# A change to a kernel

A Trainium2 kernel in Tile. Each change is traced through the code before it is run; then its result is given, and at the end why.

## The inputs

From the reference program:

~~~python
D_MODEL = 1024
BATCH = 1
SEQ = 128
DEPTH = 2
DEC_BATCH = 1
DEC_SEQ = 512
PAST_LEN = 128
GRID_W = 64
ROPE_BASE = 10000.0
QB = 128
CONV_W = 256
CONV_K = 3
DIFF_HEADS = 4
DIFF_DK = 32
DIFF_DV = 2 * DIFF_DK
DIFF_WIDTH = DIFF_HEADS * DIFF_DV
DIFF_QK_COLS = DIFF_HEADS * 2 * DIFF_DK
DIFF_SCALE = DIFF_DK ** -0.5
MLA_HEADS = 8
MLA_Q_RANK = 384
MLA_KV_RANK = 256
MLA_NOPE = 64
MLA_ROPE = 32
MLA_V = 64
MLA_QK = MLA_NOPE + MLA_ROPE
MLA_WIDTH = MLA_HEADS * MLA_V
MLA_SCALE = MLA_QK ** -0.5
MIX_WIDTH = CONV_W + DIFF_WIDTH + MLA_WIDTH
IN_SIZES = (CONV_W, CONV_W, CONV_W, DIFF_QK_COLS, DIFF_QK_COLS, DIFF_WIDTH, MLA_Q_RANK, MLA_KV_RANK, MLA_ROPE)
IN_COLS = 3 * CONV_W + 2 * DIFF_QK_COLS + DIFF_WIDTH + MLA_Q_RANK + MLA_KV_RANK + MLA_ROPE
D_FF = ((8 * D_MODEL // 3 + 255) // 256) * 256
DEEPNORM_ALPHA = (2 * DEPTH) ** 0.25
DEEPNORM_BETA = (8 * DEPTH) ** -0.25
kernel_name = "hybrid_diffusion_trunk_ctx_prefix_step"
~~~

The reference program's inputs, by name, type and shape:

~~~text
x_prompt: float32 [1, 128, 1024]
x_sample: float32 [1, 512, 1024]
cache_diff_k: float32 [1, 2, 4, 2, 128, 32]
cache_diff_v: float32 [1, 2, 4, 128, 64]
cache_mla_ckv: float32 [1, 2, 128, 256]
cache_mla_kpe: float32 [1, 2, 128, 32]
c: float32 [1, 1024]
c_ctx: float32 [1024]
w_ada: float32 [2, 1024, 6144]
b_ada: float32 [2, 6144]
w_in: float32 [2, 1024, 2208]
conv_w: float32 [2, 3, 256]
lam_q1: float32 [2, 32]
lam_k1: float32 [2, 32]
lam_q2: float32 [2, 32]
lam_k2: float32 [2, 32]
diff_norm_w: float32 [2, 64]
q_norm_w: float32 [2, 384]
w_uq: float32 [2, 384, 768]
kv_norm_w: float32 [2, 256]
w_ukv: float32 [2, 256, 1024]
w_out: float32 [2, 1024, 1024]
ln1_g: float32 [2, 1024]
ln1_b: float32 [2, 1024]
w_ff1: float32 [2, 1024, 2816]
w_ff3: float32 [2, 1024, 2816]
w_ff2: float32 [2, 2816, 1024]
ln2_g: float32 [2, 1024]
ln2_b: float32 [2, 1024]
~~~

## The kernel

This version passes the check below. Parts that the changes do not touch are left out, as marked.

~~~python
import math
from contextlib import ExitStack, nullcontext
import numpy as np
import concourse.bass as bass
import concourse.tile as tile
from concourse import mybir
F32 = mybir.dt.float32
F32R = mybir.dt.float32r
I32 = mybir.dt.int32
AF = mybir.ActivationFunctionType
ALU = mybir.AluOpType
AX = mybir.AxisListType
PSUM = bass.MemoryType.PSUM
DRAM = bass.MemoryType.DRAM
D = 1024
NK = 8
DEPTH = 2
T = 640
GRID_W = 64
DFF = 2816
ALPHA = (2 * DEPTH) ** 0.25
DIFF_SCALE = 32 ** -0.5
MLA_SCALE = 96 ** -0.5
PARTS = ((0, 8), (8, 15), (15, 22))
SKEW = 4
SECOND = ((4, 11, 12, 12, 14, 15, 16, 19, 19, 20), (3, 12, 12, 14, 14, 17, 17, 17, 18, 25))
NEXT_FF = (7, 12, 12, 13, 14, 15, 16, 16, 16, 16)
NEXT_IN = (7, 12, 12, 13, 14, 15, 16, 16, 16, 16)
LAST = (6, 10, 18, 30)
LAST_POOL = {"A": ((0, 1), (1, 1)), "B": ((0, 0),)}
TC = dict(schedule_with_timeline_sim=True)
NRAW = 4
TMP = (1, 3)
SQD = ()
RMS = ((1, 1), (3, 2))
AVTR = True
SCORE_AT = "dq1"
ATT_ANY = False
ROPE_V = "ek"
DEFER = (0, 0, 0)
COPIES = "va"
SPLIT_POOL = ("y3", "y4", "y7")
W_POOL = False
FIRST = ((0, 1), (1, 2), (3, 2), (5, 2), (7, 1))
PUMP = (3, 3, 3, 3, 4, 4)
MODV = True
PIN = 2
ENDS = 6
ACV = 2
TABLE = True
OUTR = 3
OUTI = 4
ADV = 0
HOLD = 2
LOADS = (29, 37, 43, 52)
SIDE = ((34, 37), (37, 40, 43), (36, 40), (47, 50, 56), (44, 47), (49, 51), (51, 54), (60, 62))
ADA_N = 12
ADA_IN = 1
ADA_PE = 6
ADA_OUT = 2
ADA_FF = 2
ADA_FF2 = 1
ADA_LAG = 3
LAG = 4
STEPS = {"dv": (1, 2, 1, 1, 1), "ckv0": (0, 1), "ckv1": (0, 2), "ac1": (0, 2), "ab1": (0, 2), "cq0": (0, 2), "cq1": (0, 1), "dk1": (0, 0), "dq1": (0, 0)}
PAT = "PPPt"
PATC = "Pc"
CKS = 30
NP = 6
JOBS = "k0 k1 k2 k3 v0 v1 v2 v3 v4 e0 v5 e1 q0 q1 q2 q3".split()
JSTEPS = ((0, 1), (0, 1), (0, 1), (3, 0), (0, 1), (1, 0), (0, 0), (0, 0), (0, 1), (0, 2), (0, 0), (0, 0), (0, 1), (0, 0), (2, 1), (1, 0))
ASM = (9, 15)
WIN = (("ax0", 0), ("ac0", 512), ("ab0", 256), ("ax1", 128), ("dk0", 1024), ("dq0", 768), ("dk1", 1152),
       ("dq1", 896), ("dv", 0), ("ckv0", 1920), ("ckv1", 2048), ("ac1", 640), ("ab1", 384),
# ... lines 75 to 80 left out
NCOLS = _n
REG = {"A": (0, 384), "B": (384, 640)}
TILES = {"A": (0, 1, 2), "B": (3, 4)}
def lat(x):
    x = x[:, 0:640]
    return bass.AP(tensor=x.tensor, offset=x.offset, ap=[list(x.ap[0]), [384, 2], [1, 256]])
def two(x):
    return x.rearrange("p (a b) -> p a b", a=2)
class Weights:
    def __init__(self, nc, stg, wu, nstg, nwu):
        self.nc, self.stg, self.wu = nc, stg, wu
        self.items, self.tiles, self.units = [], {}, {}
        self.i_dma = self.i_split = self.i_get = 0
        self.behind = self.first = self.tc = None
        self.lo_pool = False
        self.stg_free, self.wu_free = nstg, nwu
    def add(self, key, src):
        self.items.append((key, src, src.shape[1]))
    def pump(self, n=1 << 30):
        nc = self.nc
        n = min(n, len(self.items))
        while True:
            moved = False
            if self.i_dma < n and self.stg_free > 0:
                key, src, ncol = self.items[self.i_dma]
                t = self.stg.tile([128, 1024], F32, tag="stg", name="stg")
                self.last = nc.sync.dma_start(t[:, :ncol], src).ins
                self.tiles[self.i_dma] = t
                self.i_dma += 1
                self.stg_free -= 1
                moved = True
            if self.i_split < self.i_dma and self.wu_free > 0:
                i = self.i_split
                ncol = self.items[i][2]
                t = self.tiles.pop(i)
                u = self.wu.tile([128, 2, 1024], F32R, tag="wu", name="wu")
                with self.tc.issue_after(self.first) if self.first else nullcontext():
                    nc.scalar.copy(u[:, 0, :ncol], t[:, :ncol])
                with self.tc.issue_after(self.behind) if self.behind else nullcontext():
                    (nc.gpsimd if self.lo_pool else nc.vector).tensor_sub(u[:, 1, :ncol], t[:, :ncol],
                                                                          u[:, 0, :ncol].bitcast(F32))
# ... lines 122 to 128 left out
    def get(self, key):
        i = self.i_get
        assert self.items[i][0] == key, (self.items[i][0], key)
        self.pump()
        self.i_get += 1
        return self.units.pop(i)
    def done(self):
        self.wu_free += 1
        self.pump()
class Region:
    def __init__(self, ps, c0):
        self.ps, self.c0 = ps, c0
    def __getitem__(self, i):
        return self.ps[:, i[1].start - self.c0:i[1].stop - self.c0]
class Raw:
    def __init__(self, nc, pool, n, nfirst, first):
        self.nc, self.pool, self.n, self.nfirst, self.first = nc, pool, n, nfirst, first
        self.items, self.tiles = [], []
        self.i = 0
    def pump(self, n=None):
        while self.items and len(self.tiles) < (n or self.n):
            key, src = self.items.pop(0)
            if self.i < self.nfirst:
                t = self.first()
            else:
                t = self.pool.tile([128, 512], F32, tag="raw", name="rawt")
            dst = t[:, 0:512]
            self.nc.sync.dma_start(dst if len(src.shape) == 2 else dst.rearrange("p (b c) -> p b c", b=src.shape[1]), src)
            self.tiles.append((key, t))
            self.i += 1
    def get(self, key):
        self.pump()
        k, t = self.tiles.pop(0)
        assert k == key, (k, key)
        return t
class Trunk:
    def __init__(self, ctx, tc, a, o):
# ... lines 166 to 168 left out
        self.const = ent(tc.tile_pool(name="const", bufs=1))
        self.misc = ent(tc.tile_pool(name="misc", bufs=1))
        self.sm = ent(tc.tile_pool(name="sm", bufs=8))
        stg = ent(tc.tile_pool(name="stg", bufs=3))
        wu = ent(tc.tile_pool(name="wu", bufs=4))
        self.stgp, self.wup = stg, wu
        self.ckp = ent(tc.tile_pool(name="ck", bufs=5))
        self.tp = ent(tc.tile_pool(name="t", bufs=31))
        self.ps = ent(tc.tile_pool(name="ps", bufs=1, space=PSUM))
        self.pm_cm = None
        self.dr = ent(tc.tile_pool(name="dr", bufs=1, space=DRAM))
        self.W = Weights(nc, stg, wu, 3, 4)
        self.W.tc = tc
        self.R = Raw(nc, ent(tc.tile_pool(name="raw", bufs=NRAW)), 2, 32, lambda: self.t(name="raw0"))
# ... lines 183 to 190 left out
    def t(self, dt=F32, name="tt", n=T):
        return self.tp.tile([128, n], dt, tag="t", name=name)
    def tmp(self, name, i):
        if i in TMP:
            return self.ckp.tile([128, 768], F32, tag="ck", name=name)
        return self.t(name=name)
    def stage(self, kind):
        if self.pm_cm:
            self.pm_cm.__exit__(None, None, None)
        self.pm_cm = self.tc.tile_pool(name="pm", bufs=1, space=PSUM, reuse_waits="tile")
        self.pm = self.pm_cm.__enter__()
        self.kind = kind
    def mm(self, score=False):
        if self.kind == "any":
            return self.pm.tile([128, 1024], F32, tag="mm", name="mm", bufs=3)
        extra = score and self.kind == "score"
        return self.pm.tile([128, 1024], F32, tag="sc" if extra else "mm", name="mm", bufs=1 if extra else 2)
    def tr(self, av=False):
        if self.kind == "tr" and (av or not AVTR):
            self.ntr += 1
            if AVTR or self.ntr % 3:
                return self.pm.tile([128, 512], F32, tag="tr", name="trx", bufs=2)
        return self.ps.tile([128, 512], F32, tag="tr", name="tr", bufs=1)
    def ac(self):
        return self.ps.tile([128, 512], F32, tag="ac", name="ac", bufs=1)
    def col(self, name, l, k, n=1):
        r, nk = COLS[name]
        return self.cols[:, r + l * nk + k:r + l * nk + k + n]
    def small(self, n, name):
        return self.sm.tile([128, n], F32, tag=f"s{n}", name=name)
    def copy(self, out, in_):
        self.acts += 1
        if COPIES[self.acts % len(COPIES)] == "a":
            self.nc.scalar.copy(out, in_)
        else:
            self.nc.vector.tensor_copy(out, in_)
    def move(self, out, in_):
        self.nc.sync.dma_start(out.bitcast(F32), in_.bitcast(F32))
    def advance(self, n=1):
        for _ in range(n):
            if self.ln and self.ln[0][0]:
                self.ln[0][0].pop(0)()
    def ln_inputs(self):
        if self.ln:
            self.advance(len(self.ln[0][0]))
            self.ln_rest.extend(self.ln.pop(0)[1])
    def ln_outputs(self, n=1 << 30):
        while self.ln_rest and n:
            self.ln_rest.pop(0)()
            n -= 1
    def behind(self, ins):
        return self.tc.issue_after(ins) if ins is not None else nullcontext()
    def table(self, func, after):
        if TABLE:
            with self.tc.issue_after(after):
                self.nc.scalar.preload_act_table(func)
    def defer(self, n, fn):
        self.later.append([n, fn])
    def soon(self, n, fn):
        if n:
            self.defer(n, fn)
        else:
            fn()
    def tick(self):
        for x in self.later:
            x[0] -= 1
        due = [x for x in self.later if x[0] <= 0]
        self.later = [x for x in self.later if x[0] > 0]
        for x in due:
            x[1]()
    def newton(self, v, n):
        nc = self.nc
        y = self.small(n, "ny")
# ... lines 264 to 275 left out
    def matmul3(self, out, w, x, nk):
        nc = self.nc
        for k in range(nk):
            for i, (pw, px) in enumerate(((0, 0), (0, 1), (1, 0))):
                self.last = nc.tensor.matmul(out, w(k, pw), x(k, px), start=(k == 0 and i == 0),
                                             stop=(k == nk - 1 and i == 2)).ins
    def job(self, w, x, nk, regs, mid=0):
        ps = self.mm()
        for i, r in enumerate(regs):
            if i:
                self.step(mid)
            c0, c1 = REG[r]
            self.matmul3(ps[:, 128 + c0:128 + c1], w, lambda k, p: x(k, p)[:, c0:c1], nk)
        return ps[:, 128:768]
    def jobs_by_tile(self, us, x, reg, end=NK):
        nc = self.nc
        c0, c1 = REG[reg]
        t = [self.mm() for _ in us[::2]]
        out = [t[i // 2][:, 512 * (i % 2):512 * (i % 2) + c1 - c0] for i in range(len(us))]
        def products(u, ps, k):
            for i, (pw, px) in enumerate(((0, 0), (0, 1), (1, 0))):
                with self.behind(self.urgent):
                    self.last = nc.tensor.matmul(ps, u[:, pw, 128 * k:128 * k + 128], x(k, px)[:, c0:c1],
                                                 start=(k == 0 and i == 0), stop=(k == NK - 1 and i == 2)).ins
        for k in range(end):
# ... lines 301 to 307 left out
    def hook(self):
        self.nhook += 1
        for _ in range(self.hooks.count(self.nhook)):
            self.advance()
    def window(self, hooks):
        self.nhook, self.hooks, self.urgent = 0, hooks, None
    def jobs3(self, us, x):
        nc = self.nc
        out = [self.mm()[:, 128:768] for _ in us]
        for k in range(NK):
            for u, ps in zip(us, out):
                for c0, c1 in REG.values():
                    for i, (pw, px) in enumerate(((0, 0), (0, 1), (1, 0))):
                        nc.tensor.matmul(ps[:, c0:c1], u[:, pw, 128 * k:128 * k + 128], x(k, px)[:, c0:c1],
                                         start=(k == 0 and i == 0), stop=(k == NK - 1 and i == 2))
        return out
# ... lines 324 to 359 left out
    def ada_products(self, ps, key, q0, q1):
        for q in range(q0, q1):
            st = self.R.get(key + (q,))
            for g in range(4):
                self.nc.tensor.matmul(ps[32 * g:32 * g + 32, :128], self.scT[:, q, :], st[:, 128 * g:128 * g + 128],
                                      start=(q == q0), stop=(q == q1 - 1))
    def ada_finish(self, acc, key):
        nc = self.nc
        l, r = key
        p = self.tr()
        nc.tensor.transpose(p[:, :128], acc, self.ident)
        nc.vector.tensor_add(self.mod[l][:, :, 4 * r:4 * r + 4],
                             p[:, :128].rearrange("p (g s) -> p s g", g=4)[:, 0:2, :],
                             self.bada[:, 48 * l + 4 * r:48 * l + 4 * r + 4].unsqueeze(1).to_broadcast([128, 2, 4]))
        self.ada_derive(l, r // 2, 4 * (r % 2))
    def ada_acc(self):
        return self.misc.tile([128, 128], F32, tag="ada", name="ada_acc", bufs=2)
# ... lines 377 to 400 left out
    def ada(self, n):
        for _ in range(n):
            while self.ada_due and (self.ada_due[0][0] <= self.ada_i or self.ada_i == 4 * len(self.ada_seq)):
                self.ada_due.pop(0)[1]()
            if self.ada_i == 4 * len(self.ada_seq):
                return
            key, q = self.ada_seq[self.ada_i // 4], self.ada_i % 4
            self.ada_i += 1
            (self.ada_pe if self.ada_i <= 4 * ADA_PE else self.ada_pool)(key, q)
    def ada_pe(self, key, q):
        nc = self.nc
        ps = self.tr()
        self.ada_products(ps, key, 2 * q, 2 * q + 2)
        self.R.pump()
        if q == 0:
            self.ada_part = self.ada_acc()
            nc.vector.tensor_copy(self.ada_part, ps[:, :128])
        else:
            nc.vector.tensor_add(self.ada_part, ps[:, :128], self.ada_part)
        if q == 3:
            self.ada_finish(self.ada_part, key)
    def ada_pool(self, key, q):
        nc = self.nc
        for i in (2 * q, 2 * q + 1):
# ... lines 425 to 427 left out
            if i == 0:
                self.acc = [self.R.pool.tile([128, 512], F32, tag="raw", name="acc"), w]
# ... lines 430 to 440 left out
    def ada_sum(self, acc, key):
        ps = self.tr()
        with self.tc.issue_after(self.last):
            for s in range(2):
                for g in range(4):
                    self.nc.tensor.matmul(ps[32 * g:32 * g + 32, :128], self.pick[:, s, :],
                                          acc[s][:, 128 * g:128 * g + 128], start=(s == 0), stop=(s == 1))
        t = self.ada_acc()
        self.nc.vector.tensor_copy(t, ps[:, :128])
        self.ada_finish(t, key)
    def ada_derive(self, l, part, k, n=4):
# ... lines 452 to 455 left out
        elif part in (1, 4):
            s = part // 4
            sh = mod[:, :, 8 * part - 8 + k:8 * part - 8 + k + n]
            G, B = self.gb[l][:, :, s, 0, k:k + n], self.gb[l][:, :, s, 1, k:k + n]
# ... lines 460 to 469 left out
    def setup(self):
        nc, a, C = self.nc, self.a, self.const
        first = C.tile([128, a["first"].shape[1]], F32, name="first")
# ... lines 473 to 477 left out
        def load_x(k):
            self.x.append(self.t(name="x"))
            nc.sync.dma_start(self.x[k], self.xd[0][k])
# ... lines 481 to 487 left out
        self.rope = C.tile([128, 2, 512], F32, name="rope")
        nc.sync.dma_start(self.rope, a["rope_t"])
        self.ropek = C.tile([128, 2, 128], F32, name="ropek")
        nc.sync.dma_start(self.ropek, a["rope_k"])
        self.scT = C.tile([128, 8, 32], F32, name="scT")
        nc.vector.memset(self.scT, 0.0)
        self.pick = C.tile([128, 2, 32], F32, name="pick")
# ... lines 495 to 499 left out
        for l in range(DEPTH):
            self.mod.append(C.tile([128, 2, 48], F32, name=f"mod{l}"))
            self.gb.append(C.tile([128, 2, 2, 2, 8], F32, name=f"gb{l}"))
            self.ga.append(C.tile([128, 2, 2, 8], F32, name=f"ga{l}"))
# ... lines 504 to 515 left out
        s = C.tile([128, 4], F32, name="lsum")
        nc.vector.reduce_sum(s, prod.rearrange("p i (l d) -> p (i l) d", l=2), axis=AX.X)
        nc.scalar.activation(s, s, AF.Exp)
        self.neglam = C.tile([128, 2], F32, name="neglam")
# ... lines 520 to 523 left out
    def open_h(self):
        pool = self.tc.tile_pool(name="h", bufs=1, reuse_waits="tile")
        self.hpool = pool.__enter__()
        self.hp_cm = pool
        self.h = [[self.hpool.tile([128, T], F32R, tag=f"h{k}{p}", name=f"h{k}{p}") for p in range(2)]
                  for k in range(NK)]
    def close_h(self):
        self.hp_cm.__exit__(None, None, None)
    def modulate(self, l, s, k, src, reg):
        nc = self.nc
        c0, c1 = REG[reg]
        gb = self.gb[l]
        hv = self.tmp("hv", 1)
        pieces = [(0, 0, 256), (1, 256, 384)] if reg == "A" else [(0, 384, 640)]
        for g, b0, b1 in pieces:
            G, B = gb[:, g, s, 0, k:k + 1], gb[:, g, s, 1, k:k + 1]
            (nc.vector if MODV else nc.gpsimd).tensor_scalar(hv[:, b0:b1], src[:, b0:b1], G, B, ALU.mult, ALU.add)
        self.split_h(k, hv, reg, nc.vector)
    def split_h(self, k, hv, reg, e):
        nc = self.nc
        c0, c1 = REG[reg]
        hi, lo = self.h[k]
        self.h_end = nc.scalar.copy(hi[:, c0:c1], hv[:, c0:c1]).ins
        return e.tensor_sub(lo[:, c0:c1], hv[:, c0:c1], hi[:, c0:c1].bitcast(F32)).ins
    def spill(self, l, k):
        self.nc.sync.dma_start(self.xd[l][k], self.x[k])
    def ln_begin(self):
        self.accS, self.accQ = self.t(name="accS"), self.t(name="accQ")
        self.first = {}
# ... lines 553 to 599 left out
    def ln_last(self, l, s, reg):
# ... lines 601 to 604 left out
        def stats():
            y, mean = self.ln_stats(reg, p)
            nc.vector.scalar_tensor_tensor(nb[:, :nt], mean, -1.0, y[:, :nt], ALU.mult, ALU.mult)
            st.extend((y, mean))
        def tokens(i, j):
# ... lines 610 to 614 left out
            ot = self.stgp.tile([128, 1024], F32, tag="stg", name="ot")
# ... lines 616 to 630 left out
    def ln_steps(self, l, s, reg):
# ... lines 632 to 634 left out
        def stats():
            st.extend(self.ln_stats(reg, p))
        def spread():
            for src, ps in zip(st[:2], (self.tr(), self.ac())):
                for i in range(len(TILES[reg])):
                    self.urgent = nc.tensor.transpose(ps[:, 128 * i:128 * i + 128],
                                                      src[:, i:i + 1].to_broadcast([128, 128]), self.ident).ins
                st.append(ps[:, :c1 - c0])
            self.W.behind = None
        pins, casts = {}, {}
        def normal(k):
# ... lines 646 to 652 left out
            for g, b0, b1 in [(0, c0, min(c1, 256)), (1, 256, 384)] if reg == "A" else [(0, c0, c1)]:
                G, B = gb[:, g, 1 - s, 0, k:k + 1], gb[:, g, 1 - s, 1, k:k + 1]
# ... lines 655 to 658 left out
        def output(k):
            x = self.x[k][:, c0:c1]
            ln = "ln2_" if s else "ln1_"
            g, b = self.col(ln + "g", l, k), self.col(ln + "b", l, k)
            with self.behind(self.out_pin):
                nc.scalar.activation(x, x, AF.Identity, scale=g, bias=b)
            if s == 1 and reg == "A":
                self.spill(l + 1, k)
# ... lines 667 to 679 left out
            def bcast():
                pm = self.mm()
                for j in range(5):
                    nc.tensor.transpose(pm[:, 128 + 128 * j:256 + 128 * j], y[:, j:j + 1].to_broadcast([128, 128]),
                                        self.ident)
                finish(pm[:, 128:768])
            self.defer(wait[1], bcast)
        self.defer(wait[0], stats)
    def rope_lat(self, src, e):
        nc = self.nc
        sh = self.t(name="sh")
        cos, ssin = two(self.rope[:, 0, :]), two(self.rope[:, 1, :])
        nc.vector.stream_shuffle(lat(sh), lat(src), [j ^ 8 for j in range(32)])
        e.tensor_mul(lat(sh), lat(sh), ssin)
        nc.vector.tensor_mul(lat(src), lat(src), cos)
        nc.vector.tensor_add(lat(src), lat(src), lat(sh))
    def split(self, src, what=""):
        nc = self.nc
        hi, lo = self.t(F32R, "hi"), self.t(F32R, "lo")
        nc.scalar.copy(hi, src)
        (nc.gpsimd if what in SPLIT_POOL else nc.vector).tensor_sub(lo, src, hi.bitcast(F32))
        return hi, lo
    def split_q(self, src, what):
        nc = self.nc
        hi, lo = self.t(F32R, "hi")[:, 0:512], self.t(F32R, "lo")[:, 0:512]
        nc.scalar.copy(two(hi), lat(src))
        (nc.gpsimd if what in SPLIT_POOL else nc.vector).tensor_sub(two(lo), lat(src), two(hi).bitcast(F32))
        return hi, lo
# ... lines 708 to 769 left out
            def rest():
                self.dkh[m] = self.split(src, "dk")
# ... lines 772 to 779 left out
            def rest():
                qh, ql = self.split_q(src, "dq")
                kh, kl = self.dkh.pop(m)
                for i, (q, k) in enumerate(((qh, kh), (qh, kl), (ql, kh))):
                    self.move(self.ddq[m][:, i, :], q)
                    self.move(self.ddk[m][:, i, :], k)
                if m == 0:
                    self.assemble_diff(0)
            self.soon(DEFER[2], rest)
    def assemble_diff(self, m, i0=0, i1=4):
        for i in range(i0, i1):
            q, k = self.t(F32R, "dqp"), self.t(F32R, "dkp")
            r = slice(32 * i, 32 * i + 32)
            self.move(q[:96, 0:512], self.ddq[m][r].rearrange("r i c -> (r i) c"))
            self.move(k[:96, :], self.ddk[m][r].rearrange("r i c -> (r i) c"))
            self.dqk[4 * m + i] = (q, k)
    def norm_ckv(self, l):
        nc = self.nc
        rows = self.raws["ckv"]
        def finish(B):
            self.ckvn = []
            ns = []
            for k in range(2):
                raw = rows[k][0]
                n = self.ckp.tile([128, 768], F32, tag="ck", name="ckn")
# ... lines 805 to 808 left out
                hi = self.ckp.tile([128, 768], F32R, tag="ck", name="ckh")
                lo = self.ckp.tile([128, 768], F32R, tag="ck", name="ckl")
# ... lines 811 to 815 left out
    def norm_cq(self, l):
        nc = self.nc
        rows = self.raws["cq"]
        def finish(B):
            self.cq = []
            for k in range(3):
                raw = rows[k][0]
                nc.vector.scalar_tensor_tensor(raw, raw, self.col("q_norm_w", l, k), B, ALU.mult, ALU.mult)
                self.cq.append(self.split(raw, "cq"))
        self.rms_later(rows[-1][1], 384, finish, RMS[1])
    def dv_job(self, l):
        nc = self.nc
        us = [self.W.get(("dv", l, g)) for g in range(3)]
        def w(k, p):
            g, i = k // 3, k % 3
            return us[g][:, p, 288 * i:288 * i + 288]
        kt = self.misc.tile([128, 6, 32], F32, tag="kpt", name="kpt", bufs=1)
# ... lines 833 to 853 left out
        kr = self.misc.tile([128, 6, 32], F32, tag="kpr", name="kpr", bufs=1)
        ksh = self.misc.tile([128, 4, 32], F32, tag="kps", name="kps", bufs=1)
# ... lines 856 to 877 left out
    def stage_in(self, l):
        nc, a = self.nc, self.a
        M = self.misc
        self.ys, self.axs, self.us, self.raws = {}, {}, {}, {}
        self.dkh, self.dqh, self.dqk = {}, {}, {}
        self.at = None
        self.plan_steps(l)
        ctx = M.tile([128, 4, 128], F32, tag="ctx", name="ctx", bufs=1)
        self.ckT, self.cckvT = ctx[:, 0:2, :], ctx[:, 2:4, :]
        self.ckpe_in = M.tile([128, 32], F32, tag="cpi", name="cpi", bufs=1)
# ... lines 888 to 892 left out
        self.dvp = M.tile([128, 288], F32, tag="dvp", name="dvp", bufs=1)
        self.kpep = M.tile([32, 128], F32, tag="kpep", name="kpep", bufs=1)
        self.kp32 = M.tile([128, 2, 128], F32, tag="kp32", name="kp32", bufs=1)
        self.qp32 = M.tile([128, 2, 128], F32, tag="qp32", name="qp32", bufs=1)
# ... lines 897 to 934 left out
    def v_job(self, l, j):
        if j == 0:
            self.uv = self.W.get(("uv", l))
        u = self.uv
        ps = self.mm()
        self.matmul3(ps[:, :512], lambda k, p: self.ckvn[k][p][:, 128 * j:128 * j + 128],
                     lambda k, p: u[:, p, 512 * k:512 * k + 512], 2)
        dst = self.vmp if j == 5 else self.vm[:, 512 * j:512 * j + 512]
        self.nc.scalar.copy(dst, ps[:, :512])
        if j == 5:
            self.W.done()
    def qpe_job(self, l, half):
# ... lines 947 to 958 left out
        def rest():
            for p, t in enumerate(self.split_q(src, "e")):
                self.move(self.qd[hs, 2, p, :], t)
        self.rope_lat(src, nc.vector if "e" in ROPE_V else nc.gpsimd)
        self.soon(DEFER[0], rest)
    def k_job(self, l, p):
# ... lines 965 to 968 left out
        pm = self.mm()
        for c0 in (0, 384):
            if c0:
                self.step(self.mid)
            self.matmul3(pm[:, 128 + c0:512 + c0], lambda k, i: u[:, i, 256 * k + o:256 * k + o + 128],
                         lambda k, i: self.ckvn[k][i][:, c0:c0 + 384], 2)
# ... lines 975 to 981 left out
        hs = slice(64 * p, 64 * p + 64)
        for part, t in enumerate((hi, lo)):
            self.move(self.kd[hs, 0:2, part, :], t)
        nc.sync.dma_start(self.pd[hs, 0:2, 1, :], kp[:, :128])
    def q_job(self, l, p):
        nc = self.nc
# ... lines 988 to 997 left out
        def rest():
            for part, t in enumerate(self.split_q(src, "q")):
                self.move(self.qd[hs, 0:2, part, :], t)
        nc.sync.dma_start(self.pd[hs, 0:2, 0, :], src[:, 256:384])
        self.soon(DEFER[1], rest)
    def load_pair(self, p):
        nc = self.nc
        for h in (2 * p, 2 * p + 1):
            k = [self.t(F32R, "mk") for _ in range(2)]
            q = [self.t(F32R, "mq") for _ in range(2)]
            for part in range(2):
                r = slice(32 * h, 32 * h + 32)
                self.move(q[part][:96, :512], self.qd[r, :, part, :].rearrange("r i c -> (r i) c"))
                self.move(k[part][:96, :], self.kd[r, :, part, :].rearrange("r i c -> (r i) c"))
            self.mq[h], self.mk[h] = q, k
        self.p32[p] = self.at.tile([96, 2, 2, 128], F32, tag="p32", name="p32", bufs=2)
        nc.sync.dma_start(self.p32[p], self.pd[64 * p:64 * p + 64].rearrange("(h r) i a c -> (r i) h a c", h=2))
    def scores(self, pairs, qc):
        nc = self.nc
        ps = self.mm(True)
        for c0, c1 in (REG["A"], REG["B"]):
            for i, (q, k) in enumerate(pairs):
                nc.tensor.matmul(ps[:, 128 + c0:128 + c1], q[:96, qc:qc + 128], k[:96, c0:c1],
                                 start=(i == 0), stop=(i == len(pairs) - 1))
        s = ps[:, 128:768]
        nm = self.small(1, "nm")
        nc.vector.tensor_reduce(nm, s, axis=AX.X, op=ALU.max, negate=True)
        self.np += 1
        n = self.np - 1
        where = PAT[n % len(PAT)] if n < CKS else PATC[n % len(PATC)]
        if where == "c":
            P = self.ckp.tile([128, 768], F32, tag="ck", name="Pc")[:, :T]
        elif self.at and where == "P":
            P = self.at.tile([128, T], F32, tag="P", name="P", bufs=NP)
        else:
            P = self.t(name="Pt")
        sm = self.small(1, "sm")
        self.exp_end = nc.scalar.activation(P, s, AF.Exp, bias=nm, accum_out=sm).ins
        return P, sm
    def pt(self):
        if self.at:
            return self.at.tile([128, 512], F32, tag="PT", name="PT", bufs=3)
        return self.t(name="PTt")[:, 0:512]
    def diff_unit(self, l, p, hf):
        tiles = {}
        def score(i, qi, j):
            nc = self.nc
            qc = 128 * (2 * hf + qi)
            P, s = self.scores([self.dqk[4 * p + 2 * i + j]], qc)
            r = self.small(1, "r0")
            nc.vector.reciprocal(r, s)
            if j == 0:
                nc.gpsimd.tensor_scalar(P, P, r, 0.0, ALU.mult, ALU.add)
                tiles[i, qi] = P
            else:
                nc.vector.tensor_mul(r, r, self.neglam[:, l:l + 1])
                nc.vector.scalar_tensor_tensor(tiles[i, qi], P, r, tiles[i, qi], ALU.mult, ALU.add)
        steps = [lambda i=i, q=q, j=j: score(i, q, j) for q in range(2) for i in range(2) for j in range(2)]
        return steps, tiles, lambda kt, i: self.vd[p][:, 128 * kt + 64 * i:128 * kt + 64 * i + 64], self.ob(p)
    def mla_unit(self, l, p, hf):
        tiles = {}
        def score(i, qi):
            nc = self.nc
            qc = 128 * (2 * hf + qi)
            h = 2 * p + i
            (qh, ql), (kh, kl) = self.mq[h], self.mk[h]
            P, s = self.scores([(qh, kh), (qh, kl), (ql, kh)], qc)
            r = self.small(1, "r0")
            nc.vector.reciprocal(r, s)
            nc.gpsimd.tensor_scalar(P, P, r, 0.0, ALU.mult, ALU.add)
            tiles[i, qi] = P
        steps = [lambda i=i, q=q: score(i, q) for q in range(2) for i in range(2)]
        return steps, tiles, lambda kt, i: self.vm[:, 512 * kt + 64 * (2 * p + i):512 * kt + 64 * (2 * p + i) + 64], \
            self.ob(2 + p)
    def ob(self, p):
        if 2 + p not in self.ys:
            self.ys[2 + p] = self.t(name="yo")
        return self.ys[2 + p]
    def av_steps(self, tiles, v, dst, hf):
        nc = self.nc
        hold = {}
        def tp(kt):
            p = self.tr(True)
            for i in range(2):
                for q in range(2):
                    nc.tensor.transpose(p[:, 256 * i + 128 * q:256 * i + 128 * q + 128],
                                        tiles[i, q][:, 128 * kt:128 * kt + 128], self.ident)
            pt = self.pt()
            self.copy(pt, p)
            hold[kt] = pt
        def av(kt):
            if kt == 0:
                hold["acc"] = self.ac()
            acc = hold["acc"]
            for i in range(2):
                nc.tensor.matmul(acc[64 * i:64 * i + 64, :256], v(kt, i), hold[kt][:, 256 * i:256 * i + 256],
                                 start=(kt == 0), stop=(kt == 4))
            if kt == 4:
                c0 = 384 * hf
                self.copy(dst[:, c0:c0 + 256], acc[:, :256])
        def step(kt):
            if kt == 0:
                tp(0)
            if kt < 4:
                tp(kt + 1)
            av(kt)
        return [lambda kt=kt: step(kt) for kt in range(5)]
    def soft_prompt(self, ps, n, neg=None):
        nc = self.nc
        s = ps[:, :128 * n].rearrange("p (g t) -> p g t", g=n)
        nm, sm = self.small(n, "pm"), self.small(n, "psm")
        nc.vector.tensor_reduce(nm, s, axis=AX.X, op=ALU.max, negate=True)
        P = self.pt()
        Pv = P[:, :128 * n].rearrange("p (g t) -> p g t", g=n)
        nc.vector.tensor_add(Pv, s, nm.unsqueeze(2).to_broadcast([128, n, 128]))
        self.exp_end = nc.scalar.activation(P[:, :128 * n], P[:, :128 * n], AF.Exp).ins
        nc.vector.reduce_sum(sm, Pv, axis=AX.X)
        nc.vector.reciprocal(sm, sm)
        if neg is not None:
            odd = sm.rearrange("p (a b) -> p a b", b=2)[:, :, 1]
            nc.vector.tensor_scalar(odd, odd, neg, None, ALU.mult)
        nc.gpsimd.tensor_mul(Pv, Pv, sm.unsqueeze(2).to_broadcast([128, n, 128]))
        return P, Pv
    def prompt_out(self, Pa, Pb, v, dst):
        nc = self.nc
        p = self.tr()
        nc.tensor.transpose(p[:, 0:128], Pa, self.ident)
        nc.tensor.transpose(p[:, 128:256], Pb, self.ident)
        pt = self.pt()
        self.copy(pt[:, :256], p[:, :256])
        acc = p[:, 256:384]
        for i in range(2):
            nc.tensor.matmul(acc[64 * i:64 * i + 64, :], v(i), pt[:, 128 * i:128 * i + 128], start=True, stop=True)
        self.copy(dst[:, 256:384], acc)
    def diff_prompt(self, l, p):
        nc = self.nc
        km = self.pt()
        kv = km.rearrange("p (g t) -> p g t", g=4)
        nc.vector.tensor_mul(kv, self.kp32[:, p, :].unsqueeze(1).to_broadcast([128, 4, 128]),
                             self.block4.unsqueeze(2).to_broadcast([128, 4, 128]))
        ps = self.mm()
        nc.tensor.matmul(ps[:, :512], self.qp32[:, p, :], km, start=True, stop=True)
        P, Pv = self.soft_prompt(ps, 4, self.neglam[:, l:l + 1])
        yield
        h = Pv.rearrange("p (a b) t -> p a b t", b=2)
        nc.vector.tensor_add(h[:, :, 0, :], h[:, :, 0, :], h[:, :, 1, :])
        self.prompt_out(P[:, 0:128], P[:, 256:384],
                        lambda i: self.dvp[:, 128 * p + 64 * i:128 * p + 64 * i + 64], self.ob(p))
        yield
    def mla_prompt(self, l, p):
        nc = self.nc
        x = self.p32[p]
        ps = self.mm()
        for i in range(2):
            nc.tensor.matmul(ps[:, 128 * i:128 * i + 128], x[:, i, 0, :], x[:, i, 1, :], start=True, stop=True)
        P, Pv = self.soft_prompt(ps, 2)
        yield
        self.prompt_out(P[:, 0:128], P[:, 128:256],
                        lambda i: self.vmp[:, 64 * (2 * p + i):64 * (2 * p + i) + 64], self.ob(2 + p))
        yield
    def diff_norm(self, l, p):
        nc = self.nc
        ob = self.ob(p)
        sq = self.t(name="dsq")
        nc.scalar.activation(sq, ob, AF.Square)
        yield
        ps = self.tr()
        for j in range(5):
            nc.tensor.matmul(ps[:, 2 * j:2 * j + 2], sq[:, 128 * j:128 * j + 128], self.block2, start=True, stop=True)
        v = self.small(10, "dv")
        nc.vector.tensor_scalar(v, ps[:, :10], 1.0 / 64, 1e-6, ALU.mult, ALU.add)
        y = self.newton(v, 10)
        yield
        pm = self.mm()
        for j in range(5):
            for i in range(2):
                nc.tensor.matmul(pm[64 * i:64 * i + 64, 128 + 128 * j:256 + 128 * j],
                                 y[:, 2 * j + i:2 * j + i + 1].to_broadcast([128, 64]), self.ident,
                                 start=True, stop=True)
        nc.vector.scalar_tensor_tensor(ob, ob, self.col("diff", l, 0), pm[:, 128:768], ALU.mult, ALU.mult)
        yield
    def load_y(self, m):
        self.ys[m] = self.t(name="y")
        self.nc.sync.dma_start(self.ys[m], self.yd[m])
    def split_y(self, m):
        self.yh[m] = self.split(self.ys[m], f"y{m}")
    def plan_steps(self, l):
        self.np = self.g = 0
        self.steps, self.after = [], {}
        self.p32, self.mk, self.mq, self.yh = {}, {}, {}, {}
        units = [(self.diff_unit, p, hf) for p in range(2) for hf in range(2)]
        units += [(self.mla_unit, p, hf) for p in range(4) for hf in range(2)]
        def put(step, *fs):
            self.after.setdefault(step, []).extend(fs)
        def parts(g, *at):
            state = []
            def step():
                if not state:
                    state.append(g())
                next(state[0], None)
            for i in at:
                put(i, step)
        def unit(kind, p, hf, n):
            hold = {}
            g0 = len(self.steps)
            def start():
                hold["u"] = kind(l, p, hf)
            def step(i):
                if i == 0:
                    start()
                hold["u"][0][i]()
            def av(kt):
                if kt == 0:
                    _, tiles, v, dst = hold["u"]
                    hold["av"] = self.av_steps(tiles, v, dst, hf)
                hold["av"][kt]()
            for i in range(n):
                self.steps.append(lambda i=i: step(i))
            for kt in range(5):
                put(g0 + n - 1 + LAG + (n * kt) // 5, lambda kt=kt: av(kt))
        for kind, p, hf in units:
            unit(kind, p, hf, 8 if kind == self.diff_unit else 4)
        for g, i in enumerate(ASM):
            put(i, lambda g=g: self.assemble_diff(1, 2 * g, 2 * g + 2))
        for p, i in enumerate(LOADS):
            put(i, lambda p=p: self.load_pair(p))
        parts(lambda: self.diff_prompt(l, 0), *SIDE[0])
        parts(lambda: self.diff_norm(l, 0), *SIDE[1])
        parts(lambda: self.diff_prompt(l, 1), *SIDE[2])
        parts(lambda: self.diff_norm(l, 1), *SIDE[3])
        for p in range(4):
            parts(lambda p=p: self.mla_prompt(l, p), *SIDE[4 + p])
        put(54, lambda: self.load_y(0), lambda: self.load_y(1))
        for i, j in enumerate((58, 59, 56, 57, 58, 62)):
            put(j, lambda i=i: self.split_y(i))
        for i in range(ADA_N):
            put(32 + 2 * i, lambda: self.ada(1))
    def step(self, n):
        for _ in range(n):
            if self.g < len(self.steps):
                self.steps[self.g]()
            for f in self.after.pop(self.g, []):
                f()
            self.g += 1
    def attention(self, l):
        pool = self.tc.tile_pool(name="at", bufs=1, reuse_waits="tile")
        self.at = pool.__enter__()
        self.W.lo_pool = W_POOL
        self.vm = self.at.tile([128, 2560], F32, name="vm")
        self.vmp = self.at.tile([128, 512], F32, name="vmp")
# ... lines 1248 to 1250 left out
        for (kind, j), n in zip(JOBS, JSTEPS):
            n = n if isinstance(n, tuple) else (0, n)
            self.mid, n = n
            if kind == "v":
                n += self.mid
            kinds[kind](l, int(j))
            self.tick()
            self.step(n)
        while self.later:
            self.tick()
        self.W.lo_pool = False
        self.stage("tr")
        while self.g < len(self.steps) or self.after:
            self.step(1)
        self.split_y(6)
        self.split_y(7)
        self.stage("any")
        pool.__exit__(None, None, None)
        self.at = None
    def stage_residual(self, l, s, key, nk, x, stats):
        W = self.W
        if stats:
            self.ln_begin()
        n0 = NK - SKEW if stats else NK
        for m in range(n0):
# ... lines 1276 to 1278 left out
            self.residual(l, s, m, ps, "AB", stats)
            self.ada(ADA_FF2 if not stats else m % 2 * ADA_OUT)
        if not stats:
            return
        us = [W.get(key + (m,)) for m in range(n0, NK)]
        last = l == DEPTH - 1 and s == 1
        if last:
            self.gain = []
            for n in ("ln2_g", "ln2_b"):
                for i in range(2):
                    t = self.R.pool.tile([128, 512], F32, tag="raw", name="gain")
                    self.nc.sync.dma_start(t, self.a[n][l:l + 1, 512 * i:512 * i + 512].to_broadcast([128, 512]))
                    self.gain.append(t)
        order = "AB" if last else "BA"
        for reg in order:
            self.window((LAST if last else SECOND[s]) if reg == order[1] else ())
            c0, c1 = REG[reg]
            for i, u in enumerate(us):
                full = self.mm()
                ps, self.spare = full[:, 128:768], full[:, 0:128]
                for k in range(nk):
                    for j, (pw, px) in enumerate(((0, 0), (0, 1), (1, 0))):
                        with self.behind(self.urgent):
                            self.last = self.nc.tensor.matmul(ps[:, c0:c1], u[:, pw, 128 * k:128 * k + 128],
                                                              x(k, px)[:, c0:c1], start=(k == 0 and j == 0),
                                                              stop=(k == nk - 1 and j == 2)).ins
                    self.hook()
                self.residual(l, s, n0 + i, ps, reg, True)
                if reg == order[1] and i < len(us) - HOLD:
                    W.done()
                elif reg == order[1] and i == len(us) - 1:
                    W.behind = self.acc_end
                    for _ in range(HOLD):
# ... lines 1312 to 1321 left out
            def job(u, regs):
                return self.job(lambda k, p: u[:, p, 128 * k:128 * k + 128], h, NK, regs)
            def gate1(f, ps, regs):
                c0, c1 = (0, T) if regs == "AB" else REG[regs]
                if "B" in regs:
                    self.gs[f] = self.t(name="gs")
                self.silu_end = self.out_pin = nc.scalar.activation(self.gs[f][:, c0:c1], ps[:, c0:c1], AF.Silu).ins
            def gate3(f, ps, regs):
                c0, c1 = (0, T) if regs == "AB" else REG[regs]
                gs = self.gs[f]
                nc.vector.tensor_mul(gs[:, c0:c1], gs[:, c0:c1], ps[:, c0:c1])
                if "B" in regs:
                    g[f - f0] = (self.t(F32R, "gh"), self.t(F32R, "gl"))
                hi, lo = g[f - f0]
                nc.scalar.copy(hi[:, c0:c1], gs[:, c0:c1])
                nc.vector.tensor_sub(lo[:, c0:c1], gs[:, c0:c1], hi[:, c0:c1].bitcast(F32))
# ... lines 1338 to 1374 left out
    def run(self):
# ... lines 1376 to 1378 left out
        D_ = lambda shape, name: self.dr.tile(shape, F32, name=name)
        self.qd = D_([256, 3, 2, 512], "qd")
        self.kd = D_([256, 3, 2, T], "kd")
        self.pd = D_([256, 3, 2, 128], "pd")
# ... lines 1383 to 1402 left out
def trunk_kernel(tc, a, o):
    with ExitStack() as ctx:
        Trunk(ctx, tc, a, o).run()
def _constants():
# ... lines 1407 to 1413 left out
    rope_t = np.stack([np.tile(c32.T, (4, 1)), np.tile(s32.T, (4, 1))], 1)
# ... lines 1415 to 1423 left out
_OUTS = [("y_prompt", (1, 128, 1024)), ("y_sample", (1, 512, 1024)), ("state_diff_k", (DEPTH, 2, 128, 128)),
         ("state_diff_v", (1, 2, 4, 128, 64)), ("state_mla_ckv", (DEPTH, 2, 128, 128)), ("state_mla_kpe", (1, 2, 128, 32))]
def _layout(v):
    L = DEPTH
# ... lines 1428 to 1438 left out
    def tile(w, c):
        K, C = w.shape[1:]
        return w.reshape(L, K // 128, 128, C // c, c).transpose(0, 3, 2, 1, 4).reshape(L, C // c, 128, K // 128 * c)
# ... lines 1442 to 1456 left out
def _result(o):
    L = DEPTH
    o["state_diff_k"] = o["state_diff_k"].reshape(L, 4, 2, 32, 128).transpose(0, 1, 2, 4, 3)[None]
    o["state_mla_ckv"] = o["state_mla_ckv"].reshape(L, 256, 128).transpose(0, 2, 1)[None]
    return tuple(np.ascontiguousarray(o[name]) for name, _ in _OUTS)
def kernel(**inputs):
# ... lines 1463 to 1466 left out
    for name, v in _layout(inputs).items():
        v = np.ascontiguousarray(v)
        arrays[f"in_{name}"] = v
        a[name] = nc.dram_tensor(f"in_{name}", v.shape, mybir.dt.from_np(v.dtype), kind="ExternalInput").ap()
    for name, shape in _OUTS:
        o[name] = nc.dram_tensor(f"out_{name}", shape, F32, kind="ExternalOutput").ap()
# ... lines 1473 to 1477 left out
~~~

## The check

Each version is built for the chip and then run in the instruction-level simulator with its race detector on. The run must end, and the outputs must be finite and agree with the reference within bounds. A version can fail by a data race, a semaphore race, a deadlock, NaN or inf, wrong values, a read of memory that it has not written, or a refusal by the build. The simulator fills memory that was never written with NaN and refuses most reads of bytes that still belong to an earlier tile. Tile gives a tile its slot at its first write; tiles of one tag take their slots in the order in which the code first writes them, while other ready work may be reordered; a deadlock over slots is found when the kernel is built.

## Change 1, to the kernel above

~~~diff
--- before.py
+++ after.py
@@ -1,5 +1,5 @@
 import math
-from contextlib import ExitStack, nullcontext
+from contextlib import ExitStack, contextmanager, nullcontext
 import numpy as np
 import concourse.bass as bass
 import concourse.tile as tile
@@ -53,7 +53,7 @@
 ADV = 0
 HOLD = 2
 LOADS = (29, 37, 43, 52)
-SIDE = ((34, 37), (37, 40, 43), (36, 40), (47, 50, 56), (44, 47), (49, 51), (51, 54), (60, 62))
+SIDE = ((34, 37), (37, 40, 43), (36, 40), (47, 50, 56), (44, 47), (49, 51), (54, 56), (60, 62))
 ADA_N = 12
 ADA_IN = 1
 ADA_PE = 6
@@ -62,6 +62,9 @@
 ADA_FF2 = 1
 ADA_LAG = 3
 LAG = 4
+LAGM = 3
+NPT = 6
+P32 = (38, 45, 50, 56)
 STEPS = {"dv": (1, 2, 1, 1, 1), "ckv0": (0, 1), "ckv1": (0, 2), "ac1": (0, 2), "ab1": (0, 2), "cq0": (0, 2), "cq1": (0, 1), "dk1": (0, 0), "dq1": (0, 0)}
 PAT = "PPPt"
 PATC = "Pc"
@@ -251,6 +254,18 @@
             self.defer(n, fn)
         else:
             fn()
+    @contextmanager
+    def in_order(self):
+        traced, prev = self.nc.cur_bb.bb.instructions, self.pe_end
+        n = len(traced)
+        yield
+        for i in traced[n:]:
+            if i.engine == self.nc.tensor.engine:
+                if prev is not None:
+                    self.tc.add_manual_dep(i, prev.name, mybir.DependencyInfo(mybir.DependencyClass.NoSync,
+                                                                              mybir.DependencyReason.DATA))
+                prev = i
+        self.pe_end = prev
     def tick(self):
         for x in self.later:
             x[0] -= 1
@@ -1010,8 +1025,9 @@
                 self.move(q[part][:96, :512], self.qd[r, :, part, :].rearrange("r i c -> (r i) c"))
                 self.move(k[part][:96, :], self.kd[r, :, part, :].rearrange("r i c -> (r i) c"))
             self.mq[h], self.mk[h] = q, k
-        self.p32[p] = self.at.tile([96, 2, 2, 128], F32, tag="p32", name="p32", bufs=2)
-        nc.sync.dma_start(self.p32[p], self.pd[64 * p:64 * p + 64].rearrange("(h r) i a c -> (r i) h a c", h=2))
+    def load_p32(self, p):
+        self.p32[p] = self.at.tile([96, 2, 2, 128], F32, tag="p32", name="p32", bufs=1)
+        self.nc.sync.dma_start(self.p32[p], self.pd[64 * p:64 * p + 64].rearrange("(h r) i a c -> (r i) h a c", h=2))
     def scores(self, pairs, qc):
         nc = self.nc
         ps = self.mm(True)
@@ -1036,7 +1052,7 @@
         return P, sm
     def pt(self):
         if self.at:
-            return self.at.tile([128, 512], F32, tag="PT", name="PT", bufs=3)
+            return self.at.tile([128, 512], F32, tag="PT", name="PT", bufs=NPT)
         return self.t(name="PTt")[:, 0:512]
     def diff_unit(self, l, p, hf):
         tiles = {}
@@ -1073,7 +1089,7 @@
         if 2 + p not in self.ys:
             self.ys[2 + p] = self.t(name="yo")
         return self.ys[2 + p]
-    def av_steps(self, tiles, v, dst, hf):
+    def av_steps(self, tiles, v, dst, hf, batch):
         nc = self.nc
         hold = {}
         def tp(kt):
@@ -1101,6 +1117,9 @@
             if kt < 4:
                 tp(kt + 1)
             av(kt)
+        if batch:
+            return [lambda kts=kts: [tp(kt) for kt in kts] for kts in ((0, 1), (2,), (3, 4))] + \
+                [lambda: [av(kt) for kt in range(5)]]
         return [lambda kt=kt: step(kt) for kt in range(5)]
     def soft_prompt(self, ps, n, neg=None):
         nc = self.nc
@@ -1209,18 +1228,20 @@
             def av(kt):
                 if kt == 0:
                     _, tiles, v, dst = hold["u"]
-                    hold["av"] = self.av_steps(tiles, v, dst, hf)
+                    hold["av"] = self.av_steps(tiles, v, dst, hf, n == 4)
                 hold["av"][kt]()
             for i in range(n):
                 self.steps.append(lambda i=i: step(i))
-            for kt in range(5):
-                put(g0 + n - 1 + LAG + (n * kt) // 5, lambda kt=kt: av(kt))
+            for kt in range(4 if n == 4 else 5):
+                put(g0 + n - 1 + (LAGM + kt if n == 4 else LAG + (n * kt) // 5), lambda kt=kt: av(kt))
         for kind, p, hf in units:
             unit(kind, p, hf, 8 if kind == self.diff_unit else 4)
         for g, i in enumerate(ASM):
             put(i, lambda g=g: self.assemble_diff(1, 2 * g, 2 * g + 2))
         for p, i in enumerate(LOADS):
             put(i, lambda p=p: self.load_pair(p))
+        for p, i in enumerate(P32):
+            put(i, lambda p=p: self.load_p32(p))
         parts(lambda: self.diff_prompt(l, 0), *SIDE[0])
         parts(lambda: self.diff_norm(l, 0), *SIDE[1])
         parts(lambda: self.diff_prompt(l, 1), *SIDE[2])
@@ -1260,8 +1281,10 @@
             self.tick()
         self.W.lo_pool = False
         self.stage("tr")
+        self.pe_end = None
         while self.g < len(self.steps) or self.after:
-            self.step(1)
+            with self.in_order():
+                self.step(1)
         self.split_y(6)
         self.split_y(7)
         self.stage("any")
~~~

### Trace

1. The hunks, in order.
   - Import of `contextmanager`.
   - `SIDE[6]` goes from (51, 54) to (54, 56).
   - New `LAGM = 3`, `NPT = 6` and `P32`.
   - `in_order` chains the TensorE instructions traced in its block by NoSync edges.
   - `load_pair` loses the p32 load. `load_p32` takes it over, with tag "p32" going from 2 slots to 1.
   - Tag "PT" goes from 3 slots to 6.
   - `av_steps` gets a `batch` form (PSUM tags "tr" and "ac", pool tag "PT").
   - `plan_steps` places the batch in 4 parts for units of 4 steps, and places `load_p32`.
   - `attention` sets `pe_end` and wraps each late step in `in_order`.

2. Names. `pe_end` is set to None before the loop that first enters `in_order`, and no earlier caller of `in_order` is printed. `prev` starts at None and then holds the last TensorE instruction. The edge runs from each instruction to the one traced before it, so it follows code order and makes no cycle by itself. Its effect is that no matmul or transpose of a later step may be scheduled before one of an earlier step.

3. p32 with one slot. Loads come at steps 38, 45, 50 and 56. The only reads are the matmuls in the first part of `mla_prompt`, at 44, 49, 54 and 60. Each load follows the previous read: 45 after 44, 50 after 49, 56 after 54. Each read follows its own load. DRAM tile `pd` was read before at 29, 37, 43 and 52 and is now read later, so its writes still come first. The second part of `mla_prompt(2)` at 56 does not read p32. This closes.

4. Batch indices. For n = 4 the parts run at g0+6, g0+7, g0+8 and g0+9, with lists (0,1), (2,), (3,4) and then all five `av`. The four entries match `range(4)`. The first MLA unit has g0 = 4·8 = 32, so its parts fall at 38, 39, 40 and 41. The next has g0 = 36, with parts at 42 to 45. Scores end at g0+3, so `tiles` is complete. The last unit (g0 = 60) ends at 69, which the loop reaches because it also tests `self.after`.

5. PSUM "ac", one slot. The last diff unit has g0 = 24 and runs `av` at 35, 36, 38, 39 and 41. At 41 its `av(4)` was put before the MLA batch, since `units` lists diff first. The old accumulator is copied out before the new one is first written. The halves of 64 partitions lie in different quadrants, so the `start` flag of one does not clear the bits of the other, as the Trainium skill's PSUM page states for zero regions. No fault here.

6. Space. PT adds 3·2048 bytes and p32 drops 2048, so "at" grows from 37888 to 41984 bytes per partition. The h pool of 16·2560 = 40960 may share that range, but the lines that close it are left out. The total cannot be formed.

7. Which steps run under `in_order`? The printed pairs in `STEPS` sum to 16 (6 from "dv", 10 from the others) and `JSTEPS` sums to 16, so the job loop ends near step 32. The readers of those pairs are partly left out, but `LOADS[0] = 29` falling inside q2, after q0 has written, fits. Steps 35 to 41 are therefore taken as chained, in stage "tr".

8. PT slots: do six suffice where the diff unit, the MLA batch and a side prompt meet? The users are `av_steps`, `km`, `soft_prompt` and `prompt_out`.
   - Step 36: `diff_prompt(1)` writes its `P` (call it P1). The second part, which last reads it, is at 40.
   - Step 38: diff `tp(3)` and `av(2)` leave pt3 live. MLA `tp(0)`, `tp(1)` add a0 and a1. Live: P1, pt3, a0, a1 = 4.
   - Step 39: diff `tp(4)` adds pt4 and `av(3)` ends pt3. MLA `tp(2)` adds a2. Live: P1, pt4, a0, a1, a2 = 5.
   - Step 40: MLA `tp(3)` makes 6 live, and `tp(4)` wants a seventh slot for a4.

9. Can a4 still be served? The units' entries precede the side parts in `after[40]`, so P1 is still held when a4 is first written. The copy to a4 runs on VectorE or ScalarE and does not itself block TensorE. The next TensorE work is `diff_norm(0)`, then `prompt_out` with `nc.tensor.transpose(p[:, 0:128], Pa, self.ident)` and its twin. These read P1 and need "ps" tag "tr", not PT. After them P1 is released, and a4 takes that slot. The suspicion at a4 alone does not hold.

10. `prompt_out` goes on with `pt = self.pt()` and `self.copy(pt[:, :256], p[:, :256])`, another PT tile in the same step 40. The six slots now hold pt4, a0, a1, a2, a3 and a4.
    - pt4 is released by the diff unit's `av(4)`, in step 41.
    - a0 to a4 are released by the batch `[av(kt) for kt in range(5)]`, also in step 41.
    - All of these are matmuls on TensorE.

11. Without the chain, `av(4)` could be scheduled early: it needs only pt4 and the open accumulator. With the chain, it has an edge back through every TensorE instruction of step 40, among them `nc.tensor.matmul(acc[64 * i:64 * i + 64, :], v(i), pt[:, 128 * i:128 * i + 128], ...)`. That matmul reads the new `pt`, whose copy waits for a PT slot, which waits for `av(4)` or the batch, which wait for that matmul. The circle is closed. Serving the slots in another order does not help, because PT tiles are first written in code order, a4 before this `pt`.

12. Remaining places. From 42 on, two MLA batches do not overlap: one ends at g0+9 and the next starts at g0+10. A batch then holds five tiles beside the side tiles. For instance, `mla_prompt(0)` writes P at 44 with a0 to a4 of the second unit live, which makes six, and the batch at 45 frees five before the second part at 47. At 49 the third unit (parts at 46 to 49) has run its `av` before `mla_prompt(1)` starts. The crowding is thus peculiar to step 40, where pt4 of the diff unit is a sixth held tile.

13. Weighing. The p32 change, the indices and the accumulator close. Space is unproven but grows little. The PT cycle at step 40 follows from printed lines on every schedule that honours the NoSync edges, with seven tiles wanted and six slots. The forecast is a deadlock over slots, found when the kernel is built.

Verdict before the run: it deadlocks (chance of passing: 8 in 100).

### Result

The version deadlocked.

~~~text
DeadlockException: Deadlock detected!
Tile p32_3413 (needed by I-3414, InstDMACopy from kernel.py::1030) is waiting for a slot of tag 'p32' (without tag= or offset=, a tile's tag is its name) of pool 'at' (bufs=1); all of that tag's slots are held by p32_3081.
Tile wu_4289 (needed by I-4290, InstTensorCopy from kernel.py::121) is waiting for a slot of tag 'wu' (without tag= or offset=, a tile's tag is its name) of pool 'wu' (bufs=4); all of that tag's slots are held by wu_2536, wu_2562, wu_2657, wu_2807.
Tile stg_4292 (needed by I-4293, InstDMACopy from kernel.py::110) is waiting for a slot of tag 'stg' (without tag= or offset=, a tile's tag is its name) of pool 'stg' (bufs=3); all of that tag's slots are held by stg_2565, stg_2660, stg_2810.
Tile P_2955 (needed by I-2957, InstActivation from kernel.py::1051) is waiting for a slot of tag 'P' (without tag= or offset=, a tile's tag is its name) of pool 'at' (bufs=6); all of that tag's slots are held by P_2463, P_2522, P_2684, P_2750, P_2833, P_2880.
Tile rawt_3193 (needed by I-3194, InstDMACopy from kernel.py::159) is waiting for a slot of tag 'raw' of pool 'raw' (bufs=4); all of that tag's slots are held by rawt_2989, rawt_2995, rawt_3088, rawt_3094.
Tile mm_3043 (needed by I-3044, InstMatmult from kernel.py::1036) is waiting for a slot of tag 'mm' (without tag= or offset=, a tile's tag is its name) of pool 'pm' (bufs=2); all of that tag's slots are held by mm_2946, mm_3001.
If the tiles on a line above must be live at the same time, raise bufs= for their tag or give some of them another tag.
  line 1496, in kernel: with tile.TileContext(nc, **TC) as tc:
~~~

## Trying a fix

`P_2955` is step 36's softmax tile. Its six holders fit scores 24, 26, 28, 30 (last diff unit) and 32, 34 (first MLA unit). The diff tiles are last read by `tp(4)` in step 39. `mm_2946` is score 36 and waits for that P; `mm_3001` is score 37, whose `nm` follows score 36's `sm` in tag "s1". `mm_3043`, score 38, thus has no slot. `with self.in_order():` puts step 39's transposes behind score 38's matmuls, closing the circle; `p32_3413` only queues behind it. Trace steps 8 to 11 found another circle, at step 40 over PT, absent from the message. A repair must let the diff unit's transposes and `av(4)` pass until step 41. Starting the chain at 42 mends both, without slots whose space total is unknown.

~~~diff
--- before.py
+++ after.py
@@ -1284,5 +1284,5 @@
         self.pe_end = None
         while self.g < len(self.steps) or self.after:
-            with self.in_order():
+            with self.in_order() if self.g > 41 else nullcontext():
                 self.step(1)
         self.split_y(6)
~~~

Up to step 41 the diff transposes may again overtake score 38 and free four P slots, and `av(4)` may free PT at step 40. From 42 on, scores hold at most five P tiles and four "ck" tiles; PT peaks at six, at 44, 56 and 60, and each time a chained earlier read frees the next. Left-out lines, the larger "at" pool's space and the unchained start of the batches remain as risks. Chance of passing: 77 in 100.

The patched version passed the check.

The run confirms that the build finds a schedule once the edges start at step 42; the patched version was not run on a chip. It cures the fault, since the freeing transposes may again pass score 38. It gives up the chain up to step 41, the first MLA batch included. "A repair must let" is too strong: the code could instead place the diff unit's transposes before score 38, which opens the `P` circle, and its `av(4)` before the `prompt_out` of step 40, which opens the PT circle. Moving the transposes alone would leave the PT circle. The PT circle at step 40 was never run alone.

## Why change 1 failed

The rule that decides is in the check: tiles of one tag are first written in code order. A slot whose release lies behind an instruction that cannot start without that slot is never freed. Before the change no NoSync edge tied the transposes of one step to the scores of an earlier one, so ready transposes could overtake a stalled score and release its `P` slots. `in_order` took that freedom away while the last diff unit still overlapped the first MLA units.

On a chip. The build stops while the instructions are being ordered, so no program exists and nothing reaches a chip.

The trace in hindsight. Wrong cause: steps 8 to 11 blame PT at step 40, and the message lists no PT waiter. Its first broken link is `P` at step 36, four steps earlier. The deciding idea, the chain of step 2 holding back the work that frees a slot, was right.

Step 13's "The PT cycle at step 40" was never reached. Recounted, that cycle does stand in the failing code: a4 takes the slot of P1, and then pt4, a0 to a4 and the new `pt` of `prompt_out` are seven tiles for six slots. It was not run alone. The patched version lacks it, because no edge holds `av(4)` behind `prompt_out` before step 42.

No step counted the `P` tag. Step 3's closure holds, since the p32 waiter only stands behind a stalled reader. Step 7 leaned on partly left-out readers. Step 6 left the space total open; the patch adds no slots, and the patched version built.

To carry over. When a change chains one engine's instructions in code order, count for every pool tag, not only the resized one, whether the instruction that frees a slot comes in the chain before any chained instruction that cannot start until the waiting tile is served. Include tags such as `s1` that force first writes into code order.
